# A change to a kernel

A Trainium2 kernel in Tile. Each change is traced through the code before it is run; then its result is given, and at the end why.

## The inputs

From the reference program:

~~~python
D_MODEL = 1024
BATCH = 1
SEQ = 512
DEPTH = 1
N_META = 16
CHUNK = 64
N_PAD = CHUNK - N_META
GLA_HEADS = 4
GLA_DK = 128
GLA_DV = 256
GLA_KEY = GLA_HEADS * GLA_DK
GLA_VAL = GLA_HEADS * GLA_DV
GATE_RANK = 16
GATE_TAU = 16.0
SSM_WIDTH = D_MODEL
SSM_GROUP = 16
SSM_GROUPS = SSM_WIDTH // SSM_GROUP
SSM_STATE = 64
D_FF = 4 * D_MODEL
EPS = 1e-6
Q_END = GLA_KEY
K_END = Q_END + GLA_KEY
V_END = K_END + GLA_VAL
R_END = V_END + GLA_VAL
A_END = R_END + GATE_RANK
U_END = A_END + SSM_WIDTH
G1_END = U_END + D_MODEL
IN_WIDTH = G1_END + D_MODEL
N_HEADS = 8
QK_NOPE_DIM = 64
QK_ROPE_DIM = 32
V_HEAD_DIM = 64
Q_LORA_RANK = 384
KV_LORA_RANK = 256
ROPE_BASE = 10000.0
Q_BLOCK = 128
QK_DIM = QK_NOPE_DIM + QK_ROPE_DIM
ATTN_WIDTH = N_HEADS * V_HEAD_DIM
CONV_CHANNELS = 512
CONV_KERNEL = 31
N_GROUPS = 4
EXPERTS_PER_GROUP = 8
TOP_K_IN_GROUP = 2
D_EXPERT = 128
IN_COLS = Q_LORA_RANK + KV_LORA_RANK + QK_ROPE_DIM + 2 * CONV_CHANNELS + 2 * D_MODEL
def setup_inputs(seed=0):
    out = dict(first_inputs(seed))
    for name, value in second_inputs(seed + 1).items():
        if name != "x":
            out[name + "_2"] = value
    return out
def setup_inputs(seed=0):
    import zlib
    import numpy as np
    out = dict(_drawn_inputs(seed))
    spreads = {}
    factors = {'a_re': 8.0,
     'b_re': 3.301,
     'b_im': 3.365,
     'c_re': 3.314,
     'c_im': 3.359,
     'b_glu': 4.515,
     'ada_b_2': 5.447,
     'norm1_g_2': 8.0,
     'norm2_g_2': 8.0,
     'q_norm_g_2': 8.0,
     'w_uq_2': 4.716,
     'kv_norm_g_2': 8.0,
     'conv_b_2': 8.0,
     'conv_ln_g_2': 8.0,
     'conv_ln_b_2': 8.0,
     'router_group_b_2': 8.0,
     'router_expert_b_2': 8.0,
     'final_norm_g_2': 2.754}
    for name, (base, spread) in spreads.items():
        noise = np.random.default_rng([zlib.crc32(name.encode()), seed]).standard_normal(out[name].shape)
        drawn = base * np.exp(spread * noise) if base else spread * noise
        out[name] = __import__('jax').numpy.asarray(drawn.astype(out[name].dtype))
    for name, factor in factors.items():
        out[name] = (out[name] * factor).astype(out[name].dtype)
    return out
~~~

## The kernel

This version passes the check below. Parts that the changes do not touch are left out, as marked.

~~~python
import math
from contextlib import ExitStack
import numpy as np
import concourse.bass as bass
import concourse.tile as tile
from concourse import mybir
from concourse._compat import with_exitstack
F32 = mybir.dt.float32
F32R = mybir.dt.float32r
I32 = mybir.dt.int32
BF16 = mybir.dt.bfloat16
AF = mybir.ActivationFunctionType
OP = mybir.AluOpType
PSUM = bass.MemoryType.PSUM
DRAM = bass.MemoryType.DRAM
SEQ = 512
DM = 1024
NMETA = 16
NTOK = NMETA + SEQ
# ... lines 20 to 23 left out
def _vec_layout():
    n = 0
    for name, w in (("g_mix_pre", 8), ("b_gate", 4), ("gla_norm_g", 8), ("b_glu", 16), ("g_ffn_pre", 8),
                    ("norm1_g_2", 8), ("norm2_g_2", 8), ("q_norm_g_2", 3), ("kv_norm_g_2", 2),
                    ("conv_b_2", 4), ("conv_ln_g_2", 4), ("conv_ln_b_2", 4), ("conv_w_2", 124),
# ... lines 29 to 32 left out
NVEC = _vec_layout()
class Env:
    pass
def helpers(e):
# ... lines 37 to 43 left out
    def wsplit(src, k, c, sub=nc.vector):
# ... lines 45 to 51 left out
    def wsplit_to(src, hi, lo, n, sub=nc.vector):
# ... lines 53 to 57 left out
    def row_bc(pool, src, name, bufs=1):
# ... lines 59 to 70 left out
    def rsqrt(pool, sumsq, inv_n, n, p=128):
# ... lines 72 to 79 left out
        for _ in range(3):
# ... lines 81 to 85 left out
        nc.scalar.activation(hi, src, AF.Copy, scale=scale)
        nc.vector.scalar_tensor_tensor(lo, src, scale, hi.bitcast(F32), op0=OP.mult, op1=OP.subtract)
    e.ps, e.wload, e.wsplit, e.mm3, e.rsqrt, e.split_ps = ps, wload, wsplit, mm3, rsqrt, split_ps
def vec(e, name, i=None):
    o, w = VEC[name]
    if i is None:
        return e.vec[:, o:o + w]
    return e.vec[:, o + i:o + i + 1]
def sincos_exp(e, sp, mid, keep):
    nc, tc, A = e.nc, e.tc, e.A
    V = nc.vector
    st = sp.tile([128, 3, 32], F32, name="st", bufs=1)
    nc.scalar.dma_start(st, A["ssm_a"])
    tmp = {}
    def T(name):
        if name not in tmp:
            tmp[name] = sp.tile([128, 32], F32, name="q_" + name, bufs=1)
        return tmp[name]
# ... lines 104 to 106 left out
        V.tensor_scalar(k, x, 1.4426950408889634, MAGIC, op0=OP.mult, op1=OP.add)
# ... lines 108 to 112 left out
        V.tensor_scalar(p, r, cs[7], None, op0=OP.mult)
# ... lines 114 to 116 left out
        V.tensor_scalar(z, k, 127.0, 8388608.0, op0=OP.add, op1=OP.mult)
        V.tensor_copy(ki, z)
        V.scalar_tensor_tensor(out, p, 1.0, ki.bitcast(F32), op0=OP.add, op1=OP.mult)
# ... lines 120 to 136 left out
    V.scalar_tensor_tensor(s, s, 1.0, r, op0=OP.add, op1=OP.mult)
# ... lines 138 to 142 left out
    V.tensor_scalar(c, c, 1.0, None, op0=OP.add)
# ... lines 144 to 147 left out
    V.tensor_scalar(h, m, 2.0, None, op0=OP.is_ge)
# ... lines 149 to 164 left out
    pt = sp.tile([128, 4, 32], F32, name="pt", bufs=1)
    def cmul(o0, n, x0, y):
# ... lines 167 to 170 left out
        V.tensor_mul(pt[:, :n], xi, yi)
        V.tensor_sub(pw[:, 0, o0:o0 + n], pw[:, 0, o0:o0 + n], pt[:, :n])
        V.tensor_mul(pw[:, 1, o0:o0 + n], xr, yi)
        V.tensor_mul(pt[:, :n], xi, yr)
        V.tensor_add(pw[:, 1, o0:o0 + n], pw[:, 1, o0:o0 + n], pt[:, :n])
# ... lines 176 to 217 left out
def ssm_states(e, sp):
    nc = e.nc
    V = nc.vector
    for ei in range(8):
# ... lines 222 to 224 left out
        t = [sp.tile([128, 4, 8, 16], F32, name="Gt", bufs=2) for _ in range(2)]
# ... lines 226 to 235 left out
        yield
# ... lines 237 to 242 left out
        yield
# ... lines 244 to 267 left out
    V = nc.vector
# ... lines 269 to 334 left out
def ssm_out(e, sp):
    nxt = ssm_prep(e, sp, 0)
    for ei in range(8):
        cur = nxt
        UT = ssm_load(e, sp, ei)
        yield
        if ei < 7:
            nxt = ssm_prep(e, sp, ei + 1)
        yield
# ... lines 344 to 353 left out
def normed(e, pool, x, g_row, sh_row=None):
# ... lines 355 to 358 left out
    if sh_row is not None:
# ... lines 360 to 369 left out
        src = p.rearrange("p (j t) -> p j t", j=4)
# ... lines 371 to 383 left out
    src = e.u_dram.rearrange("(g q h) j c -> g j h q c", g=2, h=16)
# ... lines 385 to 397 left out
class Weights:
    def __init__(self, e, jobs):
        self.e, self.jobs = e, iter(jobs)
        self.next = self.split()
    def split(self):
        j = next(self.jobs, None)
        return self.e.wsplit(*j) if j else None
    def __call__(self):
        w, self.next = self.next, self.split()
        return w
def gates(e, pool, ws, bp):
    nc = e.nc
    V = nc.vector
# ... lines 411 to 417 left out
    for h in range(4):
        for t0, n in ALL528:
# ... lines 420 to 422 left out
            b = vec(e, "b_gate", h)
# ... lines 424 to 430 left out
def gla_proj(e, pool, h, ws, out):
    nc = e.nc
    V = nc.vector
# ... lines 434 to 436 left out
    for b2 in range(2):
# ... lines 438 to 445 left out
        yield
# ... lines 447 to 449 left out
    for b2 in range(2):
# ... lines 451 to 455 left out
        yield
# ... lines 457 to 460 left out
    q = pool.tile([128, SEQ], F32, name="q", bufs=1)
# ... lines 462 to 464 left out
    yield
    for p, t0, n in proj_f(e, w, 0, xn, [(NMETA, SEQ)]):
        nc.scalar.activation(q, p, AF.Copy, scale=128.0 ** -0.5)
    out[:] = [q, k, v, vm, sr]
    yield
def gla_chain(e, pool, h, bp, parts):
    nc = e.nc
    V = nc.vector
# ... lines 473 to 477 left out
    E1 = pool.tile([128, SEQ], F32, name="E1", bufs=1)
    E2 = pool.tile([128, SEQ], F32, name="E2", bufs=1)
    E3 = pool.tile([128, SEQ], F32, name="E3", bufs=1)
# ... lines 481 to 507 left out
    yield
# ... lines 509 to 526 left out
    yield
# ... lines 528 to 538 left out
    yield
# ... lines 540 to 550 left out
    yield
    rs = e.rsqrt(pool, ss, 1.0 / 256, 4)
    pt = [e.ps(), e.ps()]
    for b in range(4):
        on = pool.tile([128, 256], F32, name="on", bufs=2)
        V.scalar_tensor_tensor(on, po[b], rs[:, b:b + 1], sr[:, b], op0=OP.mult, op1=OP.mult)
        for dv in range(2):
            nc.tensor.transpose(pt[dv][:, b * 128:(b + 1) * 128], on[:, dv * 128:(dv + 1) * 128], e.ident)
    for dv in range(2):
        ot = pool.tile([128, 512], F32, name="ot", bufs=1)
        nc.scalar.activation(ot, pt[dv], AF.Copy, scale=e.hg[:, 2 * h + dv:2 * h + dv + 1])
        nc.scalar.dma_start(e.o_dram[:, 2 * h + dv], ot)
    yield
def weave(main, fill, n=1):
    for _ in main:
        for _ in range(n):
            next(fill, None)
def z_gla(e, pool, ws):
    nc = e.nc
    for blk in range(4):
        w = ws()
        for m in range(2):
            (p, _, _), = proj_f(e, w, m, e.xn, [(NMETA, SEQ)])
# ... lines 574 to 576 left out
            yield
def mix_gla(e, ws):
    nc = e.nc
    V = nc.vector
# ... lines 581 to 589 left out
    for blk in range(4):
        w = ws()
        for m in range(2):
            mm = blk * 2 + m
            (po, _, _), = proj_f(e, w, m, (ohi, olo), [(0, SEQ)])
            V.scalar_tensor_tensor(e.mixed[:, mm], e.mixed[:, mm], 1.0, po, op0=OP.add, op1=OP.mult)
            yield
def z_ssm(e, pool, ws, tz):
    nc = e.nc
    for blk in range(4):
        w = ws()
        for m in range(2):
            (pz, _, _), = proj_f(e, w, m, e.xn, [(NMETA, SEQ)])
            nc.scalar.activation(tz[:, blk * 2 + m], pz, AF.Tanh, scale=0.5)
            yield
def load_gs(e, ghi, glo):
    nc = e.nc
    V = nc.vector
    for t in range(4):
        raw = e.wload(e.gs_dram[t * 128:(t + 1) * 128], DM)
        for half in range(2):
# ... lines 611 to 618 left out
            yield
def mix_ssm(e, pool, ws, gs, tz):
    nc = e.nc
    V = nc.vector
    for mm in range(8):
        wg = ws()
        (pb, _, _), = proj_f(e, wg, 1, gs, [(0, SEQ)])
        tb = pool.tile([128, 512], F32, name="mtb", bufs=2)
        nc.scalar.activation(tb, pb, AF.Tanh, scale=0.5, bias=e.hb[:, 8 + mm:9 + mm])
        V.tensor_scalar(tb, tb, 0.5, 0.5, op0=OP.mult, op1=OP.add)
        (pa, _, _), = proj_f(e, wg, 0, gs, [(0, SEQ)])
        V.scalar_tensor_tensor(tb, pa, vec(e, "b_glu", mm), tb, op0=OP.add, op1=OP.mult)
# ... lines 631 to 638 left out
def t_block(e, act, ws, t, n_k, late=0):
    nc = e.nc
    out = [e.ps() for _ in range(len(ws) // 2)]
# ... lines 642 to 650 left out
def split_unit(e, pool, src, sub=None):
# ... lines 652 to 656 left out
    V = nc.vector
# ... lines 658 to 693 left out
def ada_part(e, pool, i):
    nc, A = e.nc, e.A
    V = nc.vector
    acc = pool.tile([128, DM], F32, name="aacc", bufs=1)
    for k in range(8):
# ... lines 699 to 704 left out
        yield
# ... lines 706 to 714 left out
    yield
def ffn(e, pool, fill):
    nc, A = e.nc, e.A
    V = nc.vector
    pools = [(e.xp, e.xp), (e.mb, e.mb2)]
    acc = e.unit(e.mb, "facc").rearrange("p (t d) -> p t d", t=4)
    for c in range(4):
# ... lines 722 to 724 left out
        for blk in range(4):
# ... lines 726 to 729 left out
            for m in range(2):
# ... lines 731 to 734 left out
                else:
                    (p, _, _), = proj_f(e, w, m, e.hn, [(0, SEQ)])
# ... lines 737 to 741 left out
            next(fill, None)
        if c < 3:
            for blk in range(4):
# ... lines 745 to 756 left out
                next(fill, None)
    for _ in fill:
        pass
    e.facc, e.hid = acc, (hh, hl)
def ffn_end(e, pool):
    nc, A = e.nc, e.A
    V = nc.vector
# ... lines 764 to 766 left out
    e.h2 = [e.unit(e.mb2, "h2", F32R).rearrange("p (k t) -> p k t", k=8) for _ in range(2)]
# ... lines 768 to 815 left out
    x01 = rows(0, 2)
    for blk in range(2):
        pair(blk, 1)
    wl = [split_unit(e, e.xp, A["w_lat"][b], nc.gpsimd) for b in range(2)]
    x2 = last(2)
    x3 = last(3)
    for t in range(2):
        turn(e, x01[t], *e.h2, t)
    lat(wl[0])
    lat(wl[1])
    turn(e, x2[0], *e.h2, 2)
    lat(e.wsplit(A["w_lat"][2], 8, 256))
    turn(e, x3[0], *e.h2, 3)
def lat_half(e, w, t2):
    p = e.ps()
    for j in range(2):
        t = t2 * 2 + j
        e.mm3(p[:, j * 256:j * 256 + 256], e.h2, w, range(8), slice(t * 128, t * 128 + 128), slice(0, 256))
    return p
def ada_rows(e, pool, gname, i_scale, i_shift):
    nc = e.nc
    m, sh = (pool.tile([128, DM], F32, name=n) for n in ("mrow", "srow"))
    nc.scalar.dma_start(sh, e.A[gname].to_broadcast([128, DM]))
    nc.scalar.dma_start(m, e.ada_dram[:, i_scale * DM:(i_scale + 1) * DM].to_broadcast([128, DM]))
    nc.vector.scalar_tensor_tensor(m, m, 1.0, sh, op0=OP.add, op1=OP.mult)
    nc.scalar.dma_start(sh, e.ada_dram[:, i_shift * DM:(i_shift + 1) * DM].to_broadcast([128, DM]))
    return m, sh
def rope_tables(e, pool):
    nc, A = e.nc, e.A
    V = nc.vector
    pi = pool.tile([128, 64], I32, name="pi")
    nc.scalar.dma_start(pi, A["pos8"])
    t = {n: pool.tile([128, 64], F32, name="rt" + n) for n in ("x", "k", "r", "r2", "s", "c", "f", "m", "h", "b", "d", "e")}
    out = pool.tile([128, 3, 64], F32, name="rto")
    fr = pool.tile([128, 1], F32, name="rtf")
    nc.scalar.dma_start(fr, A["inv_freq"])
    V.tensor_copy(t["x"], pi)
    V.tensor_scalar(t["x"], t["x"], fr, None, op0=OP.mult)
    sincos(V, t, t["x"])
    V.tensor_sub(t["d"], t["c"], t["s"])
    V.tensor_mul(t["d"], t["d"], t["b"])
    V.tensor_add(t["d"], t["s"], t["d"])
    V.tensor_mul(out[:, 1], t["d"], t["h"])
    V.tensor_scalar(out[:, 2], out[:, 1], -1.0, None, op0=OP.mult)
    V.tensor_add(t["e"], t["c"], t["s"])
    V.tensor_mul(t["e"], t["e"], t["b"])
    V.tensor_sub(t["e"], t["c"], t["e"])
    V.tensor_mul(out[:, 0], t["e"], t["h"])
    nc.scalar.dma_start(e.rope_dram.rearrange("a f (b j) -> (f b) a j", b=8), out)
def sincos(V, t, th):
    kq, r, r2, s, c, f, m, h, b = (t[n] for n in ("k", "r", "r2", "s", "c", "f", "m", "h", "b"))
    V.tensor_scalar(kq, th, 2.0 / math.pi, MAGIC, op0=OP.mult, op1=OP.add)
    V.tensor_scalar(kq, kq, -MAGIC, None, op0=OP.add)
    V.scalar_tensor_tensor(r, kq, -1.5703125, th, op0=OP.mult, op1=OP.add)
    V.scalar_tensor_tensor(r, kq, -4.837512969970703125e-4, r, op0=OP.mult, op1=OP.add)
    V.scalar_tensor_tensor(r, kq, -7.54978995489188216e-8, r, op0=OP.mult, op1=OP.add)
    V.tensor_mul(r2, r, r)
    V.tensor_scalar(s, r2, 1.0 / 362880, -1.0 / 5040, op0=OP.mult, op1=OP.add)
    V.tensor_mul(s, s, r2)
    V.scalar_tensor_tensor(s, s, 1.0 / 120, r2, op0=OP.add, op1=OP.mult)
    V.scalar_tensor_tensor(s, s, -1.0 / 6, r2, op0=OP.add, op1=OP.mult)
    V.scalar_tensor_tensor(s, s, 1.0, r, op0=OP.add, op1=OP.mult)
    V.tensor_scalar(c, r2, -1.0 / 3628800, 1.0 / 40320, op0=OP.mult, op1=OP.add)
    V.tensor_mul(c, c, r2)
    V.scalar_tensor_tensor(c, c, -1.0 / 720, r2, op0=OP.add, op1=OP.mult)
    V.scalar_tensor_tensor(c, c, 1.0 / 24, r2, op0=OP.add, op1=OP.mult)
    V.scalar_tensor_tensor(c, c, -0.5, r2, op0=OP.add, op1=OP.mult)
    V.tensor_scalar(c, c, 1.0, None, op0=OP.add)
    V.tensor_scalar(f, kq, 0.25, -0.375, op0=OP.mult, op1=OP.add)
    V.tensor_scalar(f, f, MAGIC, -MAGIC, op0=OP.add, op1=OP.add)
    V.scalar_tensor_tensor(m, f, -4.0, kq, op0=OP.mult, op1=OP.add)
    V.tensor_scalar(h, m, 2.0, None, op0=OP.is_ge)
    V.scalar_tensor_tensor(b, h, -2.0, m, op0=OP.mult, op1=OP.add)
    V.tensor_scalar(h, h, -2.0, 1.0, op0=OP.mult, op1=OP.add)
def conv_in(e, pool, m):
    nc, A = e.nc, e.A
    V = nc.vector
    w = e.wsplit(A["w_cv"][m], 8, 256)
    (pb, _, _), = proj_f(e, w, 1, e.h2, [(0, SEQ)])
    tb = pool.tile([128, 512], F32, name="ctb", bufs=2)
# ... lines 896 to 919 stand in the diff
            nc.tensor.transpose(p[:, m * 128:(m + 1) * 128], e.cy[:, m, t * 128:(t + 1) * 128], e.ident)
        st = pool.tile([128, 6], F32, name="bst", bufs=2)
        ag = pool.tile([128, 2], F32, name="bag", bufs=2)
        V.bn_stats(st, p)
        V.bn_aggr(ag, st)
# ... lines 925 to 938 stand in the diff
        w, p0 = e.lat[b] if b < len(e.lat) else (e.wsplit(A["w_lat"][b], 8, 256), None)
        for t2 in range(2):
            p = p0 if p0 is not None and t2 == 0 else lat_half(e, w, t2)
            for j in range(2):
                nc.scalar.copy(T[t2 * 2 + j][:, b * 256:b * 256 + 256], p[:, j * 256:j * 256 + 256])
def latents_norm(e, pool, x, t, pk):
    nc = e.nc
    V = nc.vector
    for k0, nk, dst, gname in ((0, 3, e.ql, "q_norm_g_2"), (3, 2, e.kl, "kv_norm_g_2")):
        n = nk * 128
        xs = x[:, k0 * 128:k0 * 128 + n]
        rs = row_rms(e, pool, [xs], 128, 1.0 / n)
        V.tensor_scalar(xs, xs, rs, None, op0=OP.mult)
        p = e.ps()
        for k in range(nk):
            nc.tensor.transpose(p[:, k * 128:(k + 1) * 128], xs[:, k * 128:(k + 1) * 128], e.ident)
        for k in range(nk):
            e.split_ps(dst[0][:, k, t * 128:(t + 1) * 128], dst[1][:, k, t * 128:(t + 1) * 128],
                       p[:, k * 128:(k + 1) * 128], vec(e, gname, k))
    nc.tensor.transpose(pk[:, t * 128:(t + 1) * 128], x[:, 640:768], e.ident)
def key_rope(e, pool, pk):
    nc = e.nc
    V = nc.vector
    m = pool.tile([128, 512], F32, name="kpm", bufs=1)
    V.tensor_mul(m[0:64], pk[0:64], e.cs[1][0:64])
    V.tensor_mul(m[64:128], pk[64:128], e.cs[0][64:128])
    p = e.ps()
    nc.tensor.matmul(p, lhsT=e.pair, rhs=m, start=True, stop=True)
    for i, R in ((0, slice(64, 128)), (1, slice(0, 64))):
        nc.scalar.copy(e.kt[i][0][R], p[R])
        V.tensor_sub(e.kt[i][1][R], p[R], e.kt[i][0][R].bitcast(F32))
def gate_steps(e, pool, slots):
    nc, A = e.nc, e.A
    jobs = [(g, m) for g in range(2) for m in range(8)]
    def load(i):
        g, m = jobs[i]
        w = slots[i % 2]
        hi, lo = w[:, :1024], w[:, 1024:]
        e.wsplit_to(A[("w_gc", "w_ga")[g]][m], hi, lo, 1024)
        return (hi.rearrange("p (k c) -> p k c", k=8), lo.rearrange("p (k c) -> p k c", k=8))
    nxt = load(0)
    for i, (g, m) in enumerate(jobs):
        w = nxt
        if i + 1 < len(jobs):
            nxt = load(i + 1)
        p = e.ps()
        e.mm3(p, w, e.h2, range(4), slice(0, 128), slice(0, SEQ), last=False)
        yield
        e.mm3(p, w, e.h2, range(4, 8), slice(0, 128), slice(0, SEQ), first=False)
        th = e.gth[i % 2]
        nc.scalar.activation(th, p, AF.Tanh, scale=0.5)
        nc.scalar.dma_start(e.gate_dram[g, m], th)
        yield
def attention(e, pool, conv):
    nc, A = e.nc, e.A
    V = nc.vector
    scale = 96.0 ** -0.5
    e.vs = e.unit(e.mb, "vs", F32R).rearrange("p (t h d) -> p t h d", t=4, h=8)
    slot = [e.wp.tile([128, 2048], F32R, name=n, tag=n, bufs=e.w_bufs) for n in ("whi", "wlo", "whi", "wlo")]
    def view(s, k, n):
        return (s[:, :k * n].rearrange("p (k c) -> p k c", k=k), s[:, k * n:2 * k * n].rearrange("p (k c) -> p k c", k=k))
    def load(src, s, k, n):
        e.wsplit_to(src, s[:, :k * n], s[:, k * n:2 * k * n], k * n)
        return view(s, k, n)
    wk = load(A["w_uk"], slot[0], 2, 512)
    wv = load(A["w_uv"], slot[2], 2, 512)
    wq = load(A["w_uq"][0], slot[1], 3, 256)
    gates = None
    state = {}
    def kproj(pair):
        state["pk"] = pk = e.ps()
        e.mm3(pk, wk, e.kl, range(2), slice(pair * 128, pair * 128 + 128), slice(0, 512))
    def kcopy(h):
        pk, k = state["pk"], e.kt[h % 2]
        N = slice(64 * (h % 2), 64 * (h % 2) + 64)
        nc.scalar.copy(k[0][N], pk[N])
        V.tensor_sub(k[1][N], pk[N], k[0][N].bitcast(F32))
    def qproj(h):
        odd = h % 2
        p = e.ps()
        e.mm3(p, wq, e.ql, range(3), slice(odd * 128, odd * 128 + 128), slice(0, 512))
        m = e.u6[:, 2048 + 512 * odd:2560 + 512 * odd]
        V.tensor_mul(m, p, e.cs[odd])
        nc.scalar.copy(e.qs[odd][0], m)
        V.tensor_sub(e.qs[odd][1], m, e.qs[odd][0].bitcast(F32))
    def scores(g):
        h, t = divmod(g, 4)
        q, k = e.qs[h % 2], e.kt[h % 2]
        ts = slice(t * 128, t * 128 + 128)
        p = e.ps()
        nc.tensor.matmul(p, lhsT=q[0][:, ts], rhs=k[0], start=True, stop=False)
        nc.tensor.matmul(p, lhsT=q[0][:, ts], rhs=k[1], start=False, stop=False)
        nc.tensor.matmul(p, lhsT=q[1][:, ts], rhs=k[0], start=False, stop=False)
        nc.tensor.matmul(p, lhsT=e.id16, rhs=e.mask[:, t], start=False, stop=True)
        P = e.pt[g % 4]
        st = pool.tile([128, 4], F32, name="ast", bufs=4)
        V.reduce_max(st[:, 0:1], p, axis=mybir.AxisListType.X)
        V.tensor_scalar(st[:, 1:2], st[:, 0:1], -scale, None, op0=OP.mult)
        nc.scalar.activation(P, p, AF.Exp, scale=scale, bias=st[:, 1:2], accum_out=st[:, 2:3])
        V.reciprocal(st[:, 3:4], st[:, 2:3])
        d = pool.tile([128, 128], F32, name="adg", bufs=2)
        V.tensor_scalar(d, e.ident, st[:, 3:4], None, op0=OP.mult)
        return P, d
    def transposed(g, P, d):
        PT = e.PT[g // 2 % 2]
        p = e.ps()
        for kb in range(4):
            nc.tensor.matmul(p[:, kb * 128:(kb + 1) * 128], lhsT=P[:, kb * 128:(kb + 1) * 128], rhs=d,
                             start=True, stop=True)
        c = (g % 2) * 128
        src = p.rearrange("p (b q) -> p b q", b=4)
        nc.scalar.copy(PT[0][:, :, c:c + 128], src)
        return V.tensor_sub(PT[1][:, :, c:c + 128], src, PT[0][:, :, c:c + 128].bitcast(F32))
    def values(g2):
        h, t2 = divmod(g2, 2)
        if t2 == 0:
            state["po"] = e.ps()
        po = state["po"]
        PT = e.PT[g2 % 2]
        for kb in range(4):
            for i in range(2):
                nc.tensor.matmul(po[:, t2 * 256:t2 * 256 + 256], lhsT=e.vs[:, kb, h, :], rhs=PT[i][:, kb],
                                 start=(kb == 0 and i == 0), stop=(kb == 3 and i == 1))
        if t2 == 1:
            odd = h % 2
            sl = e.osl
            nc.scalar.copy(sl[64:128], po[64:128])
            V.tensor_add(e.at[64 * odd:64 * odd + 64, h // 2], po[0:64], sl[64:128])
    kproj(0)
    kcopy(0)
    qproj(0)
    for t in range(4):
        p = e.ps()
        e.mm3(p, e.kl, wv, range(2), slice(t * 128, t * 128 + 128), slice(0, 512))
        src = p.rearrange("p (h d) -> p h d", h=8)
        nc.scalar.copy(e.vs[:, t, :, 0:64], src)
        V.tensor_sub(e.vs[:, t, :, 64:128], src, e.vs[:, t, :, 0:64].bitcast(F32))
        if t == 0:
            cur = scores(0)
    gates = gate_steps(e, pool, (slot[3], slot[2]))
    for g in range(32):
        h, t = divmod(g, 4)
        nxt = scores(g + 1) if g < 31 else None
        if t == 0 and h % 2 == 1 and h < 7:
            wq = load(A["w_uq"][h // 2 + 1], slot[1], 3, 256)
            kproj(h // 2 + 1)
        if g > 0 and g % 2 == 0:
            values(g // 2 - 1)
        next(gates, None)
        if t == 1 and h < 7:
            kcopy(h + 1)
            qproj(h + 1)
# ... lines 1091 to 1097 stand in the diff
        pass
    for _ in gates:
        pass
def mix2(e, pool, wslots):
    nc, A = e.nc, e.A
    V = nc.vector
    cs = e.unit(e.mb, "cfs", F32R)
    ats = e.unit(e.mb, "ats", F32R)
    mixed = e.unit(e.mb, "mixed2").rearrange("p (m t) -> p m t", m=8)
    mh = e.unit(e.xp, "mh2", F32R).rearrange("p (m t) -> p m t", m=8)
    ml = e.unit(e.xp, "ml2", F32R).rearrange("p (m t) -> p m t", m=8)
    v4 = lambda a: a.rearrange("p (k t) -> p k t", k=4)
    ch, cl = v4(cs[:, :2048]), v4(cs[:, 2048:])
    ah, al = v4(ats[:, :2048]), v4(ats[:, 2048:])
    for m in range(4):
        f = e.cf[:, m]
        th = pool.tile([128, 512], F32, name="cth", bufs=2)
        nc.scalar.activation(th, f, AF.Tanh, scale=e.hcg[:, m:m + 1], bias=e.hcb[:, m:m + 1])
        V.tensor_scalar(f, f, vec(e, "conv_ln_g_2", m), vec(e, "conv_ln_b_2", m), op0=OP.mult, op1=OP.add)
        V.scalar_tensor_tensor(f, th, 1.0, f, op0=OP.add, op1=OP.mult)
        nc.scalar.activation(ch[:, m], f, AF.Copy, scale=0.5)
        V.scalar_tensor_tensor(cl[:, m], f, 0.5, ch[:, m].bitcast(F32), op0=OP.mult, op1=OP.subtract)
    for m in range(4):
        nc.scalar.copy(ah[:, m], e.at[:, m])
        V.tensor_sub(al[:, m], e.at[:, m], ah[:, m].bitcast(F32))
    ws = Weights(e, [(A[n][half], 4, 512) for n in ("w_co", "w_oa") for half in range(2)])
    pieces = iter([p for j in range(2) for p in expert_pieces(e, j, wslots[j])])
    for g, src in ((0, (ch, cl)), (1, (ah, al))):
        for half in range(2):
            w = ws()
            for b in range(4):
                m = half * 4 + b
                th = pool.tile([128, 512], F32, name="gtl", bufs=3)
                nc.gpsimd.dma_start(th, e.gate_dram[g, m])
                p = e.ps()
                if b % 2:
                    for dst, piece in [next(pieces, (None, None))]:
                        if dst is not None:
                            nc.sync.dma_start(dst, piece)
                e.mm3(p, w, src, range(4), slice(b * 128, b * 128 + 128), slice(0, 512))
                if g == 0:
                    V.scalar_tensor_tensor(mixed[:, m], th, 1.0, p, op0=OP.add, op1=OP.mult)
                else:
                    V.scalar_tensor_tensor(th, th, 1.0, p, op0=OP.add, op1=OP.mult)
                    nc.gpsimd.tensor_add(th, th, mixed[:, m])
                    nc.scalar.activation(mh[:, m], th, AF.Copy, scale=0.5)
                    V.scalar_tensor_tensor(ml[:, m], th, 0.5, mh[:, m].bitcast(F32), op0=OP.mult, op1=OP.subtract)
    e.mix = (mh, ml)
def mixer2_out(e, pool, wslots):
    nc, A = e.nc, e.A
    V = nc.vector
    gt1 = pool.tile([128, DM], F32, name="gt1")
    bufs = [e.wp.tile([128, 2048], dt, name=n, tag=n, bufs=e.w_bufs) for n, dt in (("whi", F32), ("whi", F32R), ("wlo", F32R))]
    def split(i):
        raw, hi, lo = (b[:, 1024 * (i % 2):1024 * (i % 2) + 1024] for b in bufs)
        e.last_load = nc.sync.dma_start(raw, A["w_out_2"][i // 2][:, 4 * (i % 2):4 * (i % 2) + 4].rearrange("p k c -> p (k c)"))
        nc.scalar.copy(hi, raw)
        V.tensor_sub(lo, raw, hi.bitcast(F32))
        return tuple(w.rearrange("p (k c) -> p k c", k=4) for w in (hi, lo))
    nxt = split(0)
    pieces = [p for j in (2, 3, 4) for p in expert_pieces(e, j, wslots[j])]
    row = lambda i: e.ada_dram[:, i * DM:(i + 1) * DM]
    mc, sc = e.m2c, e.sh2c
    nc.sync.dma_start(gt1, row(2).to_broadcast([128, DM]))
    for t in range(4):
        nc.sync.dma_start(e.x2[:, t], e.x1_dram[t * 128:(t + 1) * 128])
    for dst, i in ((mc, 4), (sc, 3)):
        nc.sync.dma_start(dst, row(i).rearrange("o (k p) -> p (o k)", p=128))
    ss = pool.tile([128, 4, 4], F32, name="x2ss")
    jk = pool.tile([128, 256], BF16, name="x2jk")
    pl = e.ps()
    def router():
        V.scalar_tensor_tensor(mc, mc, 1.0, vec(e, "norm2_g_2"), op0=OP.add, op1=OP.mult)
        w = pool.tile([128, 8, 36], F32, name="rsh")
        col = lambda c: c[:, :, None].to_broadcast([128, 8, 36])
        V.tensor_mul(w, e.rw, col(sc))
        p = e.ps()[:, :36]
        for k in range(8):
            nc.tensor.matmul(p, lhsT=e.ones, rhs=w[:, k], start=(k == 0), stop=(k == 7))
        V.tensor_add(e.rb, e.rb, p)
# ... lines 1178 to 1207 left out
    def rows(t, rs):
        V.scalar_tensor_tensor(e.lg[:, t], pl[:, t * 36:t * 36 + 36], rs, e.rb, op0=OP.mult, op1=OP.add)
        if t == 0:
            e.h3 = [e.wp.tile([128, 2, DM], F32, name="h3", tag="whi", bufs=2) for _ in range(2)]
# ... lines 1212 to 1248 left out
def carve(*views):
    left = [[v, 0] for v in views]
    def cut(name, *sh):
        n = math.prod(sh)
        v = next(v for v in left if v[1] + n <= v[0].shape[1])
# ... lines 1254 to 1260 left out
def route(e, pool, T):
    nc = e.nc
    V = nc.vector
# ... lines 1264 to 1266 left out
    def first_max(x, sh, name):
# ... lines 1268 to 1270 left out
        V.reduce_max(m, x, axis=X)
        yield m, oh
        V.tensor_tensor(q, x, bc(m), op=OP.is_ge)
        yield
        d = e.desc[(slice(None),) + (None,) * (len(sh) - 1) + (slice(8 - n, None),)]
        V.tensor_mul(q, q, d.to_broadcast([128, *sh]))
        yield
        V.reduce_max(b, q, axis=X)
        yield
        V.tensor_tensor(oh, q, bc(b), op=OP.is_equal)
    first, top = first_max(el, (4, 4, 8), "e1"), first_max(g, (4, 4), "g")
    m1, o1 = next(first)
    gm, og = next(top)
    weave(first, top)
    for _ in top:
        pass
# ... lines 1287 to 1289 left out
    m2, o2 = next(second)
    for _ in second:
        pass
# ... lines 1293 to 1312 left out
    V.reduce_sum(e.rank, pr2, axis=X)
# ... lines 1314 to 1322 left out
    V = nc.vector
# ... lines 1324 to 1335 left out
    V.tensor_scalar(w, x, 1.0, None, op0=OP.add)
# ... lines 1337 to 1357 left out
def slots(e, pool, oh, rnd=None):
    V = e.nc.vector
    rk = e.rank
    if rnd is not None:
# ... lines 1362 to 1368 left out
    V.tensor_scalar(idx, p[:, 0:16], float(2 * SEQ), None, op0=OP.add)
    return idx
def slots_rest(e, pool, oh):
    V = e.nc.vector
    p = slot_sums(e, oh, slice(1, 3))
    idx = pool.tile([128, 16], I32, name="sidy")
    V.tensor_scalar(idx, p[:, 0:16], float(2 * SEQ), None, op0=OP.add)
# ... lines 1376 to 1378 left out
def expert_pieces(e, j, slot):
    wg, wd = slot
    for i in range(2):
        yield wg[i] if isinstance(wg, list) else wg[:, i], e.A["w_eg"][j][:, i]
    yield wd, e.A["w_ed"][j]
def expert_weights(e, j, slot, which=slice(0, 3)):
    for dst, src in list(expert_pieces(e, j, slot))[which]:
        e.nc.sync.dma_start(dst, src)
def expert_rows(e, xg, j, idx):
    e.nc.gpsimd.indirect_dma_start(out=xg, out_offset=None, in_=e.h3_dram,
                                   in_offset=bass.IndirectOffsetOnAxis(ap=idx[:, j:j + 1], axis=0),
                                   bounds_check=SEQ - 1, oob_is_err=False)
# ... lines 1391 to 1409 left out
    V = nc.vector
# ... lines 1411 to 1420 left out
def expert_down(e, pool, j, th, wd, idx, w, y):
    nc = e.nc
    V = nc.vector
# ... lines 1424 to 1437 left out
    st = nc.gpsimd.indirect_dma_start(out=e.eo_dram, in_=y, in_offset=None,
                                      out_offset=bass.IndirectOffsetOnAxis(ap=idx[:, j:j + 1], axis=0),
                                      bounds_check=2 * SEQ - 1, oob_is_err=False)
# ... lines 1441 to 1445 left out
    V = nc.vector
# ... lines 1447 to 1450 left out
    src = e.eo_dram.rearrange("(a t p) d -> t p a d", a=2, t=4)
# ... lines 1452 to 1476 left out
def norm_in(e, pool):
    nc, A = e.nc, e.A
    V = nc.vector
# ... lines 1480 to 1494 left out
    for k in range(8):
# ... lines 1496 to 1499 left out
        g = vec(e, "g_mix_pre", k)
# ... lines 1501 to 1504 left out
    V.tensor_mul(xm, pm[:, :8 * NMETA].rearrange("p (k t) -> p k t", k=8),
                 vec(e, "g_mix_pre")[:, :, None].to_broadcast([128, 8, NMETA]))
    nc.scalar.copy(hi[:, :, :NMETA], xm)
    V.tensor_sub(lo[:, :, :NMETA], xm, hi[:, :, :NMETA].bitcast(F32))
def constants2(e, pool):
    nc, A = e.nc, e.A
    V = nc.vector
    V.tensor_scalar(e.hcg[:, 0:4], vec(e, "conv_ln_g_2"), 0.5, None, op0=OP.mult)
    V.tensor_scalar(e.hcg[:, 4:8], vec(e, "conv_ln_b_2"), 0.5, None, op0=OP.mult)
    rope_tables(e, pool)
def block(ctx, tc, A, out, stop=None, dbg=None):
# ... lines 1516 to 1526 left out
    V = nc.vector
# ... lines 1528 to 1531 left out
    e.gs_dram = dram("gs_dram", [SEQ, DM])
    e.x1_dram = dram("x1_dram", [SEQ, DM])
    e.rope_dram = dram("rope_dram", [3, 16, SEQ])
# ... lines 1535 to 1540 left out
    e.vec = c.tile([128, NVEC], F32, name="vec")
    nc.scalar.dma_start(e.vec, A["vecs"])
# ... lines 1543 to 1554 left out
    nc.gpsimd.iota(e.tid, pattern=[[128, 4]], base=-2 * SEQ, channel_multiplier=1, allow_small_or_imprecise_dtypes=True)
    e.tid2 = c.tile([128, 2, 4], F32, name="tid2")
    nc.gpsimd.iota(e.tid2, pattern=[[SEQ, 2], [128, 4]], base=-2 * SEQ, channel_multiplier=1,
# ... lines 1558 to 1562 left out
    e.h3_dram = dram("h3_dram", [SEQ, DM])
    e.eo_dram = dram("eo_dram", [2 * SEQ, DM])
    e.hg = c.tile([128, 8], F32, name="hg")
    V.tensor_scalar(e.hg, vec(e, "gla_norm_g"), 0.5, None, op0=OP.mult)
    e.hb = c.tile([128, 16], F32, name="hb")
    V.tensor_scalar(e.hb, vec(e, "b_glu"), 0.5, None, op0=OP.mult)
# ... lines 1569 to 1611 left out
    parts = [[] for _ in range(4)]
    weave(gla_proj(e, gp, 0, ws, parts[0]), states, 2)
    for _ in states:
        pass
# ... lines 1616 to 1626 left out
    for _ in gla_chain(e, gp, 3, bp, parts[3]):
        next(zg, None)
        next(outs, None)
    for _ in zg:
        next(outs, None)
# ... lines 1632 to 1635 left out
    for _ in outs:
        pass
    s3.close()
    s_keep.close()
    e.mb2 = sR.enter_context(P(name="mb2", bufs=3, **R))
    with P(name="ms", bufs=1, **Lf) as mp:
        ghi = e.mb2.tile([128, 8, 512], F32R, name="ghi", tag="u", bufs=3)
        glo = e.mb2.tile([128, 8, 512], F32R, name="glo", tag="u", bufs=3)
        tz = e.mb2.tile([128, 8, 512], F32, name="tz", tag="u", bufs=3)
        weave(z_ssm(e, mp, ws, tz), load_gs(e, ghi, glo))
        constants2(e, mp)
        mix_ssm(e, mp, ws, (ghi, glo), tz)
    if stop == 1:
        return dbg(e)
    with P(name="f0", bufs=1, **Lf) as fp:
        mixer_out(e, fp)
    if stop == 2:
        return dbg(e)
    with P(name="f1", bufs=1, **Lf) as fp:
        e.ca = fp.tile([128, 8], F32, name="ca")
        cv = vec(e, "c_2")
        nc.scalar.activation(e.ca, cv, AF.Tanh, scale=0.5)
        V.scalar_tensor_tensor(e.ca, e.ca, 1.0, cv, op0=OP.add, op1=OP.mult)
        V.tensor_scalar(e.ca, e.ca, 0.5, None, op0=OP.mult)
        def ada():
            for i in range(6):
                yield from ada_part(e, fp, i)
        def two(it):
            while True:
                try:
                    next(it)
                    next(it)
                except StopIteration:
                    return
                yield
        ffn(e, fp, two(ada()))
    with P(name="f2", bufs=1, **Lf) as fp:
        ffn_end(e, fp)
    if stop == 3:
        return dbg(e)
    with P(name="b0", bufs=1, **Lf) as bp2:
        e.mask = bp2.tile([128, 4, SEQ], BF16, name="mask")
        e.id16 = bp2.tile([128, 128], BF16, name="id16")
        V.tensor_copy(e.id16, e.ident)
        e.cw = bp2.tile([128, 124], F32, name="cw")
        V.tensor_scalar(e.cw, vec(e, "conv_w_2"), 0.5, None, op0=OP.mult)
        e.kt = [[bp2.tile([128, 512], F32R, name=f"k{n}{i}") for n in ("h", "l")] for i in range(2)]
        e.u6 = e.unit(e.mb2, "u6")
        e.cs = [e.u6[:, 3072 + 512 * i:3584 + 512 * i] for i in range(2)]
        e.at = e.u6[:, :2048].rearrange("p (m t) -> p m t", m=4)
        u2 = e.xp.tile([128, 4096], F32, name="u2", tag="u", bufs=2)
        lat = [u2[:, 768 * i:768 * i + 768] for i in range(4)]
        e.pt = [u2[:, 512 * i:512 * i + 512] for i in range(5)]
        uc = e.xp.tile([128, 4224], F32, name="uc", tag="u", bufs=2)
        e.cu = uc[:, :4 * 542].rearrange("p (m t) -> p m t", m=4)
        e.cf = uc[:, :2048].rearrange("p (m t) -> p m t", m=4)
        e.cy = uc[:, 4 * 542:4 * 542 + 2048].rearrange("p (m t) -> p m t", m=4)
        V.memset(e.cu[:, :, 0:30], 0.0)
        e.u3 = e.unit(e.mb, "u3", F32R)
        e.u4 = e.unit(e.mb, "u4", F32R)
        e.ql = [e.u3[:, i * 1536:(i + 1) * 1536].rearrange("p (k t) -> p k t", k=3) for i in range(2)]
        e.kl = [e.u4[:, i * 1024:(i + 1) * 1024].rearrange("p (k t) -> p k t", k=2) for i in range(2)]
        e.qs = [[e.u3[:, 3072 + i * 512:3584 + i * 512] for i in range(2)],
                [e.u4[:, 2048 + i * 512:2560 + i * 512] for i in range(2)]]
        with P(name="b1", bufs=1, **Lf) as bq:
            posi = bq.tile([128, SEQ], I32, name="posi")
            nc.scalar.dma_start(posi, A["pos"].to_broadcast([128, SEQ]))
            posf = bq.tile([128, SEQ], F32, name="posf")
            V.tensor_copy(posf, posi)
            pci = bq.tile([128, 4], I32, name="pci")
            nc.scalar.dma_start(pci, A["posq"])
            pcf = bq.tile([128, 4], F32, name="pcf")
            V.tensor_copy(pcf, pci)
            for t in range(4):
                V.tensor_scalar(e.mask[:, t], posf, pcf[:, t:t + 1], -1e38, op0=OP.is_gt, op1=OP.mult)
            nc.gpsimd.memset(e.cs[0][0:64], 1.0)
            nc.gpsimd.memset(e.cs[1][64:128], 1.0)
            for tile_, r0 in ((e.cs[0], 64), (e.cs[1], 0)):
                for i, a in enumerate((0, 0, 2, 1)):
                    nc.scalar.dma_start(tile_[r0 + 16 * i:r0 + 16 * i + 16], e.rope_dram[a])
# ... lines 1716 to 1725 stand in the diff
            v4 = lambda a: a.rearrange("p (b q) -> p b q", b=4)
            pt0 = bq.tile([128, 2048], F32R, name="PT0")
            e.PT = [[v4(pt0[:, :1024]), v4(pt0[:, 1024:])],
                    [v4(e.u4[:, 3072:]), v4(bq.tile([128, 1024], F32R, name="PT1"))]]
            attention(e, bq, conv_steps(e, bq))
    with P(name="b3", bufs=1, **Lf) as bq:
        wd = e.unit(e.mb2, "wd01").rearrange("p (s g d) -> p s g d", s=2, g=2)
        wslots = [(e.unit(e.mb2, f"wg{i}").rearrange("p (g k c) -> p g k c", g=2, k=8), wd[:, i]) for i in range(2)]
        mix2(e, bq, wslots)
    if stop == 4:
        return dbg(e)
    s_mb.close()
    shapes = (("wg", [128, 2, 8, 256]), ("wd", [128, 2, DM]))
    mw = ctx.enter_context(P(name="mw0", bufs=1, **R))
    e.x2 = mw.tile([128, 4, DM], F32, name="x2t")
    wslots.append([mw.tile(sh, F32, name=f"{n}2") for n, sh in shapes])
    a, b, c = (e.wp.tile([128, 2048], F32, name="wse", tag=n, bufs=2) for n in ("raw", "raw", "wlo"))
    up = lambda w: w.rearrange("p (k c) -> p k c", k=8)
    wslots.append(([up(a), up(b)], c.rearrange("p (g d) -> p g d", g=2)))
    wslots.append([mw.tile(sh, F32, name=f"{n}4") for n, sh in shapes])
    with P(name="b4", bufs=1, **Lf) as bq:
        e.rw = bq.tile([128, 8, 36], F32, name="rw")
        nc.scalar.dma_start(e.rw, A["w_rt"])
        e.rb = bq.tile([128, 36], F32, name="rb")
        nc.scalar.dma_start(e.rb, A["b_rt"].to_broadcast([128, 36]))
        mixer2_out(e, bq, wslots)
    if stop == 5:
        return dbg(e)
    sL.close()
    mw = ctx.enter_context(P(name="mw1", bufs=1, **Lf))
    wslots.append([mw.tile(sh, F32, name=f"{n}5") for n, sh in shapes])
    expert_weights(e, 5, wslots[5])
    a, b, c = e.h3[0], e.h3[1], e.wp.tile([128, 2, DM], F32, name="rows", tag="wlo", bufs=2)
    xgs = [a[:, 0], a[:, 1], b[:, 0], b[:, 1]]
    kp = ctx.enter_context(P(name="kp", bufs=1, **Lf))
    T = carve(c[:, 0], c[:, 1])
    route(e, kp, T)
    oh = T("soh", 8, 64)
    idx0 = slots(e, kp, oh)
    for x in xgs:
        nc.gpsimd.memset(x, 0.0)
    for j in range(3):
        expert_rows(e, xgs[j], j, idx0)
    route_rest(e, kp, T)
    out0 = slots_rest(e, kp, oh)
    rnd = kp.tile([128, 1], F32, name="rnd")
    V.memset(rnd, 0.0)
    nr = nc.values_load(e.rounds[0:1, 0:1], min_val=1, max_val=8)
    e.xt_bufs, e.stores = 2, []
    with P(name="mo", bufs=1, **Lf) as mp:
        n = len(wslots)
        ys = [mp.tile([128, DM], F32, name="ey"), c[:, 0], c[:, 1]]
        nxt = expert_in(e, mp, xgs[0])
        last = None
        for j in range(16):
            xT = nxt
            if j < 15:
                nxt = expert_in(e, mp, xgs[(j + 1) % 4])
            if j < 13:
                expert_rows(e, xgs[(j + 3) % 4], j + 3, idx0)
            th = expert_up(e, mp, xT, wslots[j % n][0])
            if last is not None:
                y = ys[j % 3] if j < 13 else xgs[(j - 1) % 4]
                expert_down(e, mp, j - 1, last, wslots[(j - 1) % n][1], *out0, y)
                if j - 1 + n < 16:
                    expert_weights(e, j - 1 + n, wslots[(j - 1) % n], slice(2, 3))
            if j + n < 16:
                expert_weights(e, j + n, wslots[j % n], slice(0, 2))
            last = th
        expert_down(e, mp, 15, last, wslots[15 % n][1], *out0, xgs[3])
    gf, gt2 = wslots[5][1][:, 0], wslots[5][1][:, 1]
    nc.scalar.dma_start(gf, A["final_norm_g_2"].to_broadcast([128, DM]))
    nc.scalar.dma_start(gt2, e.ada_dram[:, 5 * DM:6 * DM].to_broadcast([128, DM]))
    e.xt_bufs, e.stores = 1, []
    with tc.For_i(1, nr):
        with P(name="mo2", bufs=1, **Lf) as mp:
            V.tensor_scalar(rnd, rnd, 1.0, None, op0=OP.add)
            oh = mp.tile([128, 8, 64], F32, name="soh")
            idx = slots(e, mp, oh, rnd)
            o = slots_rest(e, mp, oh)
# ... lines 1806 to 1818 left out
def prepare(inp):
# ... lines 1820 to 1825 left out
    for name in ("g_mix_pre", "b_gate", "gla_norm_g", "b_glu", "g_ffn_pre", "norm1_g_2", "norm2_g_2",
                 "q_norm_g_2", "kv_norm_g_2", "conv_b_2", "conv_ln_g_2", "conv_ln_b_2", "ada_b_2", "c_2"):
# ... lines 1828 to 1876 left out
    A["pos"] = pos.reshape(1, SEQ)
# ... lines 1878 to 1904 left out
def kernel(**inputs):
# ... lines 1906 to 1913 left out
    args.append(nc.dram_tensor("out_0_dram", (1, SEQ, DM), F32, kind="ExternalOutput").ap())
# ... lines 1915 to 1918 left out
~~~

## The check

Each version is built for the chip and then run in the instruction-level simulator with its race detector on. The run must end, and the outputs must be finite and agree with the reference within bounds. A version can fail by a data race, a semaphore race, a deadlock, NaN or inf, wrong values, a read of memory that it has not written, or a refusal by the build. The simulator fills memory that was never written with NaN and refuses most reads of bytes that still belong to an earlier tile. Tile gives a tile its slot at its first write; tiles of one tag take their slots in the order in which the code first writes them, while other ready work may be reordered; a deadlock over slots is found when the kernel is built.

## Change 1, to the kernel above

~~~diff
--- before.py
+++ after.py
@@ -896,24 +896,30 @@
     nc.scalar.activation(tb, pb, AF.Tanh, scale=0.5)
     (pa, _, _), = proj_f(e, w, 0, e.h2, [(0, SEQ)])
     V.scalar_tensor_tensor(e.cu[:, m, 30:], tb, 1.0, pa, op0=OP.add, op1=OP.mult)
+CONV_DVE = 8
+def conv_tap(e, eng, m, k, tmp=None):
+    y = e.cy[:, m]
+    src = e.cu[:, m, k:k + SEQ]
+    w = e.cw[:, m * 31 + k:m * 31 + k + 1]
+    if k == 0:
+        eng.tensor_scalar(y, src, w, vec(e, "conv_b_2", m), op0=OP.mult, op1=OP.add)
+    elif tmp is None:
+        eng.scalar_tensor_tensor(y, src, w, y, op0=OP.mult, op1=OP.add)
+    else:
+        eng.tensor_scalar(tmp, src, w, None, op0=OP.mult)
+        eng.tensor_add(y, y, tmp)
+def conv_pool(e):
+    for m, k0 in ((0, 0), (1, CONV_DVE)):
+        for k in range(k0, 31):
+            conv_tap(e, e.nc.gpsimd, m, k, e.ctmp)
+            yield
 def conv_steps(e, pool):
     nc = e.nc
     V = nc.vector
-    for m in range(4):
-        y = e.cy[:, m]
-        V = nc.gpsimd if m > 2 else nc.vector
-        for k in range(31):
-            src = e.cu[:, m, k:k + SEQ]
-            w = e.cw[:, m * 31 + k:m * 31 + k + 1]
-            if k == 0:
-                V.tensor_scalar(y, src, w, vec(e, "conv_b_2", m), op0=OP.mult, op1=OP.add)
-            elif m > 2:
-                V.tensor_scalar(e.pt[4], src, w, None, op0=OP.mult)
-                V.tensor_add(y, y, e.pt[4])
-            else:
-                V.scalar_tensor_tensor(y, src, w, y, op0=OP.mult, op1=OP.add)
+    for m, n in ((1, CONV_DVE), (2, 31), (3, 31)):
+        for k in range(n):
+            conv_tap(e, V, m, k)
             yield
-    V = nc.vector
     for t in range(4):
         p = e.ps()
         for m in range(4):
@@ -925,14 +931,13 @@
         rs = e.rsqrt(pool, ag[:, 1:2], 1.0, 1)
         yn = e.pt[4]
         V.tensor_scalar(yn, p, ag[:, 0:1], rs, op0=OP.subtract, op1=OP.mult)
-        for _ in range(2):
+        for _ in range(3):
             yield
         p = e.ps()
         for m in range(4):
             nc.tensor.transpose(p[:, m * 128:(m + 1) * 128], yn[:, m * 128:(m + 1) * 128], e.ident)
         nc.scalar.copy(e.cf[:, :, t * 128:(t + 1) * 128], p.rearrange("p (m t) -> p m t", m=4))
-        for _ in range(2):
-            yield
+        yield
 def latents_proj(e, T):
     nc, A = e.nc, e.A
     for b in range(3):
@@ -1091,7 +1096,7 @@
         last = transposed(g, *cur)
         cur = nxt
         with e.tc.issue_after(last.ins):
-            for _ in range(5 if g % 2 else 4):
+            for _ in range(3):
                 next(conv, None)
     values(15)
     for _ in conv:
@@ -1716,10 +1721,17 @@
         with P(name="b2", bufs=1, **Lf) as bq:
             latents_proj(e, lat)
             pk = e.ps()
+            taps = conv_pool(e)
+            e.ctmp = u2[:, 3584:]
             for m in range(4):
                 conv_in(e, bq, m)
                 latents_norm(e, bq, lat[m], m, pk)
+                for _ in range(4 if m else 3):
+                    next(taps)
             key_rope(e, bq, pk)
+            e.ctmp = e.pt[4]
+            for _ in taps:
+                pass
         with P(name="b2a", bufs=1, **Lf) as bq:
             e.gth = [u2[:, 3072:3584], u2[:, 3584:]]
             e.osl = u2[:, 2560:3072]
~~~

### Trace

1. The diff, hunk by hunk.
 - `CONV_DVE = 8` and `conv_tap(e, eng, m, k, tmp)`: one tap on `e.cy[:, m]`, reading `e.cu`, `e.cw` and, for k = 0, `conv_b_2`.
 - `conv_pool`: GpSimd taps for `(0, 0)` and `(1, CONV_DVE)`, with `e.ctmp` as temporary.
 - `conv_steps`: the tap loop becomes `((1, CONV_DVE), (2, 31), (3, 31))`, all on VectorE. The GpSimd path for m = 3 goes.
 - Normalisation steps: yields go from 2 + 2 to 3 + 1 per t.
 - `attention`: `range(3)` conv steps per g instead of 4 or 5.
 - `b2`: `taps = conv_pool(e)`, `e.ctmp = u2[:, 3584:]`, 3 or 4 taps per m, then `e.ctmp = e.pt[4]` and a full drain of `taps`.
 - No PSUM bank, semaphore or pool tag is added.

2. Operands of the GpSimd taps. `e.cu`, `e.cy`, `e.cw`, `e.vec` and `u2` are all SBUF tiles, so the Trainium skill's PSUM section, which bars GpSimd from PSUM, is not violated. The forms `tensor_scalar` and `tensor_add` on GpSimd with these tensors are those of the removed m > 2 branch. All operands are float32 and 512 columns wide. Legality raises nothing.

3. The temporary. `u2` has 4096 columns. `lat[i]` takes 768·i to 768·i + 768, so 0 to 3072 in all. `u2[:, 3584:]` is columns 3584–4095, disjoint from every `lat`. Each tap writes it with `tensor_scalar` before `tensor_add` reads it. It later becomes `e.gth[1]`, a view of the same tile, which access tracking orders. After the loop `e.pt[4]` is columns 2048–2559, overlapping `lat[2]` (1536–2303) and `lat[3]` (2304–3071). The last readers of those, `nc.tensor.transpose(pk[...], x[:, 640:768], ...)` and its companions in `latents_norm`, are traced before the drain, so a write after read is recorded on `u2`. No fault follows from the temporary.

4. Taps inside the m loop. Trip m = 0: `conv_in` writes `e.cu[:, 0, 30:]`, and `V.memset(e.cu[:, :, 0:30], 0.0)` came earlier. Then three taps, m = 0 with k = 0, 1, 2. Tap k = 0 writes `e.cy[:, 0]` from `src` and the bias, without reading y. Trip m = 1: k = 3 to 6. Trip m = 2: k = 7 to 10. Trip m = 3: k = 11 to 14. All 15 touch only channel block 0, whose input is written. The window for k = 14 is columns 14–525 of 542, inside the row.

5. The drain after `key_rope`. `for _ in taps: pass` runs m = 0 with k = 15 to 30, and then the pair `(1, CONV_DVE)`: m = 1 with k = 8 to 30, 23 taps. At k = 8, `k == 0` is false and `tmp` is not None, so the code is `eng.tensor_scalar(tmp, src, w, None, op0=OP.mult)` followed by `eng.tensor_add(y, y, tmp)` with y = `e.cy[:, 1]`. Who has written `e.cy[:, 1]` by then?

6. Writers of `e.cy[:, 1]`. `uc` is created at `e.xp.tile([128, 4224], F32, name="uc", tag="u", bufs=2)`. Its `cu` view covers columns 0–2167; `cy` starts at 2168, so `cy[:, 1]` is columns 2680–3191. Writes traced so far into `uc`: the memset over `cu`, `conv_in` into `cu`, and the m = 0 taps into columns 2168–2679. `e.cf` covers 0–2047 and is written only in the normalisation steps. The k = 0 tap of m = 1, the only one that initialises the block, belongs to `for m, n in ((1, CONV_DVE), ...)` in `conv_steps`.

7. When does that generator run? `attention(e, bq, conv_steps(e, bq))` sits in the `b2a` block, after `b2` closes. A generator body does not start until its first `next(conv, None)`, inside the g loop of `attention`. The 23 GpSimd taps are thus traced, all of them, before the VectorE k = 0. Could the scheduler move the VectorE write ahead? No: the GpSimd tap reads and writes y first in code order, so the later `eng.tensor_scalar(y, src, w, vec(...))` carries a write-after-read and write-after-write edge behind it. Dependencies follow the traced order.

8. Contents of columns 2680–3191 at that read. The slot belongs to tag `u` of `e.xp`, already used by earlier tiles: `ffn` lists `(e.xp, e.xp)` among its pools, and `ffn_end` splits `w_lat` with `e.xp`. The unit helper's width is in left-out lines, so which earlier tile last covered these exact columns is not visible. Either way, the bytes are not `uc`'s own writes: they are an earlier tile's, which the simulator refuses, or never written, which is equally a read of unwritten memory.

9. What would follow past that read. VectorE's k = 0 for m = 1 overwrites y with one tap plus bias, then k = 1 to 7 add. Taps 8 to 30 of block 1 are lost, so the values would also be wrong. This is downstream of the refused read.

10. Remaining places. `conv_steps` yields 8 + 31 + 31 + 4·4 = 86 against 32·3 = 96 calls, so it ends inside the loop; the trailing drain covers any rest. `yn = e.pt[4]` is written whole before its transposes, and `P = e.pt[g % 4]` uses only 0 to 3, so no overlap arises during the added yield. `p` is consumed by `V.tensor_scalar(yn, p, ...)` before the yields, so PSUM lifetimes do not lengthen. The `issue_after` block now holds no GpSimd taps, and its edge is on VectorE's own engine. Nothing further fails here.

11. Weighing. The one fault is certain on every schedule: `eng.tensor_add(y, y, tmp)` for m = 1, k = 8 reads `e.cy[:, 1]` before the k = 0 tap that gives it a value. The lost taps of step 9 come later. The forecast is a stop at the read of bytes this tile has not written.

Verdict before the run: it reads memory that it has not written, or goes out of bounds (chance of passing: 3 in 100).

### Result

The version read memory that it had not written, or went out of bounds.

~~~text
RuntimeError: Attempt to read data for sbuf tensor uc_9381 (id: 838) accessed memory that's potentially conflicting with
  - wu_8961 (line 57, id: 806)
~~~

## Trying a fix

Steps 5 to 8 found this. `uc_9381` (id 838) is the `uc` tile holding `e.cy[:, 1]`; the tile that step 8 left unnamed is `wu_8961` (line 57, id 806). GpSimd needs the initialising tap first, so VectorE should take the last `CONV_DVE` taps instead.

~~~diff
--- before.py
+++ after.py
@@ -910,6 +910,6 @@
         eng.tensor_add(y, y, tmp)
 def conv_pool(e):
-    for m, k0 in ((0, 0), (1, CONV_DVE)):
-        for k in range(k0, 31):
+    for m, n in ((0, 31), (1, 31 - CONV_DVE)):
+        for k in range(n):
             conv_tap(e, e.nc.gpsimd, m, k, e.ctmp)
             yield
@@ -917,6 +917,6 @@
     nc = e.nc
     V = nc.vector
-    for m, n in ((1, CONV_DVE), (2, 31), (3, 31)):
-        for k in range(n):
+    for m, k0 in ((2, 0), (3, 0), (1, 31 - CONV_DVE)):
+        for k in range(k0, 31):
             conv_tap(e, V, m, k)
             yield
~~~

GpSimd now traces k = 0 to 22 of block 1, so k = 0 writes `e.cy[:, 1]` with the bias before any read. VectorE adds k = 23 to 30 after blocks 2 and 3. Every block gets 31 taps in ascending order, and `conv_steps` still yields 86 times against 96 calls. The new GpSimd-to-VectorE dependency is tracked and takes no slot. A fault hidden behind the refused read remains the main risk. Chance of passing: 90 in 100.

The patched version passed the check.

The run confirms that tracing k = 0 of block 1 before the adds removes the refused read; the patched version was not run on a chip. This cures the fault and keeps the split of 23 taps on GpSimd and 8 on VectorE. VectorE's share of block 1 waits for GpSimd's 23 taps, as it already did in the order of the failing version (step 7). "GpSimd needs the initialising tap first" is too strong: either engine may issue it, if it is traced before the adds.

## Why change 1 failed

Rule, from the check's statement: the simulator refuses most reads of bytes that still belong to an earlier tile. An accumulating tap reads its block, so the block's k = 0 tap has to come earlier in code order, on whichever engine.

On a chip (not run) the code gives wrong values: the late k = 0 tap overwrites y, so taps 8 to 30 of block 1 are lost. The previous kernel was safe because each block began at k = 0 in one loop.

The trace in hindsight. The forecast was right, and for the right cause. Steps 5 to 7 decided it.

Recounted: columns 2680 to 3191, 23 taps from k = 8 to 30, 15 taps in the m loop, 86 yields against 96 calls. Three details are false, though none bears on the verdict. Step 2 calls all operands 512 columns wide, while the scalar operands `w` and `vec(e, "conv_b_2", m)` are one column. Step 3 says that each tap writes the temporary, while a k = 0 tap writes `y` directly and does not use it. Step 6 says `e.cf` is written only in the normalisation steps, while `mix2` also writes it, later.

Step 8 left open, because of left-out lines, whether the bytes were an earlier tile's or never written; the message settles it as an earlier tile's. The lost taps of step 9 are absent from the patched version, where k = 0 comes first. No run of the failing version shows them.

To carry over. When an accumulation is split between pieces of code, find which one issues the initialising write, and check that this write is traced before the first accumulate. A line in a generator is traced only when a `next` call reaches it.
